# A change to a kernel

A Trainium2 kernel in Tile for eight cores. Each change is traced through the code before it is run; then its result is given, and at the end why.

## The inputs

From the reference program:

~~~python
D_MODEL = 1024
BATCH = 1
SEQ = 512
DEPTH = 1
N_Q_HEADS = 16
N_KV_HEADS = 2
HEAD_DIM = 64
Q_PER_KV = N_Q_HEADS // N_KV_HEADS
WINDOW = 128
BLOCK = 128
ROPE_THETA = 500000.0
ROPE_DIM = HEAD_DIM // 4
ATTN_W = N_Q_HEADS * HEAD_DIM
KV_W = N_KV_HEADS * HEAD_DIM
CONV_CH = D_MODEL
CONV_WIDTH = 31
D_FF = 2816
PLE_DIM = 256
EPS = 1e-6
NEG_INF = -1e30
SPLIT_SIZES = (ATTN_W, KV_W, KV_W, 2 * CONV_CH, 2 * D_MODEL)
D_IN = sum(SPLIT_SIZES)
kernel_name = "hybrid_swa_sink_conformer_conv_macaron_ple"
_drawn_inputs = setup_float32
def setup_float32(seed: int = 0) -> dict:
    key = jax.random.key(0)
    ks = jax.random.split(key, 32)
    def nrm(k, shape, scale):
        return jax.random.normal(k, shape, jnp.float32) * scale
    def gain(k, shape):
        return 1.0 + 0.05 * jax.random.normal(k, shape, jnp.float32)
    L = DEPTH
    return {
        "x": nrm(ks[0], (BATCH, SEQ, D_MODEL), 1.0),
        "p": nrm(ks[1], (DEPTH, BATCH, SEQ, PLE_DIM), 1.0),
        "ffn1_norm": gain(ks[2], (L, D_MODEL)),
        "ffn1_wgu": nrm(ks[3], (L, D_MODEL, 2 * D_FF), D_MODEL ** -0.5),
        "ffn1_wdown": nrm(ks[4], (L, D_FF, D_MODEL), D_FF ** -0.5),
        "mix_norm": gain(ks[5], (L, D_MODEL)),
        "w_in": nrm(ks[6], (L, D_MODEL, D_IN), D_MODEL ** -0.5),
        "q_norm": gain(ks[7], (L, HEAD_DIM)),
        "k_norm": gain(ks[8], (L, HEAD_DIM)),
        "sinks": nrm(ks[9], (L, N_Q_HEADS), 0.5),
        "attn_proj": nrm(ks[10], (L, ATTN_W, D_MODEL), ATTN_W ** -0.5),
        "dw_w": nrm(ks[11], (L, CONV_WIDTH, CONV_CH), CONV_WIDTH ** -0.5),
        "dw_b": nrm(ks[12], (L, CONV_CH), 0.02),
        "conv_ln_g": gain(ks[13], (L, CONV_CH)),
        "conv_ln_b": nrm(ks[14], (L, CONV_CH), 0.02),
        "conv_proj": nrm(ks[15], (L, CONV_CH, D_MODEL), CONV_CH ** -0.5),
        "w_out": nrm(ks[16], (L, D_MODEL, D_MODEL), D_MODEL ** -0.5),
        "ffn2_norm": gain(ks[17], (L, D_MODEL)),
        "ffn2_wgu": nrm(ks[18], (L, D_MODEL, 2 * D_FF), D_MODEL ** -0.5),
        "ffn2_wdown": nrm(ks[19], (L, D_FF, D_MODEL), D_FF ** -0.5),
        "ple_proj": nrm(ks[20], (L, PLE_DIM, D_MODEL), PLE_DIM ** -0.5),
        "ple_norm": gain(ks[21], (L, D_MODEL)),
        "ple_gate_norm": gain(ks[22], (L, D_MODEL)),
        "ple_gate_w": nrm(ks[23], (L, D_MODEL, D_MODEL), D_MODEL ** -0.5),
    }
def setup_float32(seed=0):
    import zlib
    import numpy as np
    out = dict(_drawn_inputs(seed))
    spreads = {}
    factors = {'ffn1_norm': 2.785,
     'mix_norm': 2.999,
     'q_norm': 8.0,
     'k_norm': 8.0,
     'sinks': 59.437,
     'dw_b': 4.876,
     'conv_ln_g': 3.26,
     'conv_ln_b': 8.0,
     'ffn2_norm': 3.318,
     'ple_gate_norm': 53.808,
     'ple_norm': 8.0}
    for name, (base, spread) in spreads.items():
        noise = np.random.default_rng([zlib.crc32(name.encode()), seed]).standard_normal(out[name].shape)
        drawn = base * np.exp(spread * noise) if base else spread * noise
        out[name] = __import__('jax').numpy.asarray(drawn.astype(out[name].dtype))
    for name, factor in factors.items():
        out[name] = (out[name] * factor).astype(out[name].dtype)
    return out
def setup_inputs():
    return {k: jnp.asarray(v).astype(jnp.bfloat16) for k, v in setup_float32(0).items()}
~~~

## The kernel

This version passes the check below. Parts that the changes do not touch are left out, as marked.

~~~python
import ml_dtypes
import numpy as np
import concourse.bass as bass
from concourse import mybir
BF = mybir.dt.bfloat16
F32 = mybir.dt.float32
FH = mybir.dt.float16
I32 = mybir.dt.int32
AF = mybir.ActivationFunctionType
OP = mybir.AluOpType
AX = mybir.AxisListType
NCORE = 8
S = 512
D = 1024
KB = 8
FF = 2816
FS = FF // NCORE
MB = [128, 128, 96]
NCH = 2
CT = S // NCH
TS = CT // NCORE
HT = TS // 2
EPS = 1e-6
NWARM = 10
NPE = (26, 23)
AW = ("core_a", "core_b", "hbm")
def input_shard_spec():
    return {
        "ffn1_wdown": (None, AW, None),
        "ffn2_wdown": (None, AW, None),
        "dw_w": (None, None, AW),
        "dw_b": (None, AW),
        "sinks": (None, AW),
    }
# ... lines 35 to 53 left out
def kernel(tc, ins, outs):
    nc = tc.nc
    out = outs[0]
    V, A, P, T = nc.vector, nc.scalar, nc.gpsimd, nc.tensor
# ... lines 58 to 68 left out
    ):
        def rx(name, shape, dt=FH):
            return [X.tile(shape, dt, name=f"{name}{h}") for h in range(NCH)]
# ... lines 72 to 75 left out
        r2 = [X.tile([128, NCORE, KB * TS], FH, name="r2_0")]
        r2h = [X.tile([128, NCORE, KB * TS // 2], FH, name=f"r2h{i}") for i in range(2)]
# ... lines 78 to 80 left out
        with tc.collective(replica_groups=[list(range(NCORE))], shared_outs=shared, sems=5 * NCH + 11) as cc:
            free_sems = list(cc.sems)
            def exch(dst, src, **kw):
                sem = free_sems.pop(0)
                inc = cc.remote_dma_broadcast_einops(dst[:], src[:], remote_sem=sem, **kw)
                cc.wait_inc(sem, inc, acquire=[dst[:]])
            def a2a(dst, src):
                exch(dst, src, rearrange="R p S f -> S p R f")
            def ag(dst, src):
                exch(dst, src, repeat="R p f -> S p R f")
            cb = W.tile([128, 640], BF, name="cb")
            cs = W.tile([128, 4, 2, 16], F32, name="cs")
            vecs = W.tile([80, 128], BF, name="vecs")
            g3b = W.tile([128, 3, 64], BF, name="g3b")
            snk = W.tile([128, 2], BF, name="snk")
            xw = X.tile([128, KB, D], BF, name="xw")
            xs = xw[:, 0:4, :]
            xnB = xw[:, 4:8, :].rearrange("p a (b s) -> p (a b) s", s=S)
            xnT = xnB.bitcast(FH)
            xo = X.tile([NCH * TS, D], BF, name="xo", tag="xoer")
            pown = X.tile([NCH * TS, 256], BF, name="pown")
            wgu1 = W.tile([128, KB, 2 * FS], BF, name="wgu1")
            wd1 = W.tile([128, 3, D], BF, name="wd1")
            wmx = W.tile([128, KB, 768], BF, name="wmx")
            wap = W.tile([128, KB, D], BF, name="wap")
            wcp = W.tile([128, KB, D], BF, name="wcp")
            wou = W.tile([128, KB, D], BF, name="wou")
            wgu2 = wgu1
            wd2 = wd1
            wpp = W.tile([128, 2, D], BF, name="wpp")
            wgt = xw
            warm = W.tile([128, 1], F32, name="warm")
# ... lines 113 to 115 left out
            v1 = W.tile([8, 128], BF, name="v1")
            A.dma_start(out=v1[:], in_=ins["ffn1_norm"][0, :].rearrange("(k p) -> k p", p=128))
            wz = X.tile([128, 128 + S], FH, name="kT")
            V.memset(wz[:], 0.0)
            def warmup(n):
                wp = PT.tile([128, 256], F32, name="wp", tag="tr")
                for _ in range(n):
                    T.matmul(wp[:], wz[:, 0:128], wz[:, 0:256], start=True, stop=True)
            warmup(NWARM)
            sy = nc.sync
            xr = ins["x"][0].rearrange("(t p) f -> p t f", p=128)
            for t in range(2):
                sy.dma_start(out=xs[:, t, :], in_=xr[:, t, :])
# ... lines 129 to 131 left out
            for nm, n in (("dw_b", 1), ("mix_norm", 8), ("ffn2_norm", 8), ("ple_gate_norm", 8),
                          ("ple_norm", 8), ("conv_ln_g", 8), ("conv_ln_b", 8)):
                P.dma_start(out=vecs[nrow:nrow + n, :], in_=ins[nm][0, :].rearrange("(k p) -> k p", p=128))
                vrow[nm] = nrow
                nrow += n
            vec_rows = nrow
            dww = W.tile([31, 128], BF, name="dww")
            P.dma_start(out=dww[:], in_=ins["dw_w"][0, :, :])
            P.dma_start(out=cb[:, 128:640], in_=cb_d[:, 128:640])
            P.dma_start(out=cs[:].rearrange("p a b c -> p (a b c)"), in_=cs_d[:, :])
            def hold(dma, ins_after):
                if ins_after is not None:
                    tc.add_manual_dep(dma.ins, ins_after.ins.name,
                                      mybir.DependencyInfo(mybir.DependencyClass.Sync, mybir.DependencyReason.DATA),
                                      reason="load after exchange")
            def load_gu(wt, src, after=None):
                v = src[0].rearrange("(k p) f -> p k f", p=128)
                for o in range(2):
                    for half in range(2):
                        hold(sy.dma_start(
                            out=wt[:, 4 * half:4 * half + 4, o * FS:(o + 1) * FS],
                            in_=v[:, 4 * half:4 * half + 4, bass.ds(pid * FS + o * FF, FS)]), after)
            def load_dn(wt, src, after=None):
                hold(sy.dma_start(out=wt[:, 0:2, :], in_=src[0, 0:256, :].rearrange("(i p) f -> p i f", p=128)), after)
                hold(sy.dma_start(out=wt[0:96, 2, :], in_=src[0, 256:352, :]), after)
            def load_sq(wt, src, ks, after=None):
                v = src[0].rearrange("(k p) f -> p k f", p=128)
                for k in ks:
                    hold(sy.dma_start(out=wt[:, k:k + 2, :], in_=v[:, k:k + 2, :]), after)
            load_gu(wgu1, ins["ffn1_wgu"])
            for t in range(2, 4):
                sy.dma_start(out=xs[:, t, :], in_=xr[:, t, :])
            load_dn(wd1, ins["ffn1_wdown"])
            for h in range(NCH):
                sy.dma_start(out=xo[h * TS:(h + 1) * TS, :], in_=ins["x"][0, bass.ds(pid * TS + h * CT, TS), :])
                sy.dma_start(out=pown[h * TS:(h + 1) * TS, :], in_=ins["p"][0, 0, bass.ds(pid * TS + h * CT, TS), :])
            vin = ins["w_in"][0].rearrange("(k p) f -> p k f", p=128)
            pk = pid // 4
            load_sq(wpp, ins["ple_proj"], (0,))
            def load_mx(parts, after=None):
                for c0, src0, n in parts:
                    hold(sy.dma_start(out=wmx[:, :, c0:c0 + n], in_=vin[:, :, bass.ds(src0, n)]), after)
            load_mx([(0, pid * 128, 128), (128, pk * 64 + 1024, 64), (192, pk * 64 + 1152, 64), (256, pid * 128 + 1280, 128)])
            late_mx = [(384, pid * 128 + 2304, 128), (512, pid * 256 + 3328, 256)]
# ... lines 176 to 178 left out
            identh = W.tile([128, 128], FH, name="identh")
            V.tensor_copy(identh[:], ident)
            ones = W.tile([128, 128], BF, name="ones")
            V.memset(ones[:], 1.0 / D)
            rmean = ones
            onef = W.tile([3, 128], BF, name="onef")
            epsf = W.tile([3, 64], BF, name="epsf")
            qT = X.tile([128, 2, 2, 128], FH, name="qT")
            def consts1a():
                for i, nm in enumerate(("q_norm", "q_norm", "k_norm")):
                    P.dma_start(out=g3b[:, i, :], in_=ins[nm][0, :].partition_broadcast(128))
            def consts1b():
                P.dma_start(out=snk[:], in_=ins["sinks"][0, :].partition_broadcast(128))
                P.dma_start(out=epsf[:], in_=eps_d[:, :])
            def consts1c():
                P.memset(onef[:], 1.0)
                P.memset(qT[:], 0.0)
            vt = W.tile([128, vec_rows], F32, name="vt")
            wdv = W.tile([128, 31], BF, name="wdv")
            wdf = W.tile([128, 31], F32, name="wdf")
            diag = W.tile([128, NPE[0], 128], BF, name="diag")
            def consts2():
                vt_p = PT.tile([128, 2, 128], BF, name="vt_p", tag="tr")
                T.transpose(vt_p[:, 0, 0:vec_rows], vecs[0:vec_rows, :], ident[0:vec_rows, 0:vec_rows])
                T.transpose(vt_p[:, 1, 0:31], dww[:], ident[0:31, 0:31])
                V.tensor_copy(vt[:], vt_p[:, 0, 0:vec_rows])
                V.tensor_scalar(wdv[:], vt_p[:, 1, 0:31], 0.5, None, OP.mult)
                V.tensor_copy(wdf[:], wdv[:])
                for j0 in range(0, NPE[0], 8):
                    j1 = min(NPE[0], j0 + 8)
                    P.tensor_tensor(
                        diag[:, j0:j1, :],
                        ident.unsqueeze(1).to_broadcast([128, j1 - j0, 128]),
                        wdv[:, j0:j1].unsqueeze(2).to_broadcast([128, j1 - j0, 128]), OP.mult)
            idf4 = W.tile([128, 128], FH, name="idf4")
            lnb = W.tile([128, 8], FH, name="lnb")
            gq = W.tile([128, 8], F32, name="gq")
            def vec(nm):
                return vt[:, vrow[nm]:vrow[nm] + 8]
            def bc(v, n):
                return v.unsqueeze(2).to_broadcast([128, v.shape[1], n])
            snf = W.tile([128, 2, 2], F32, name="snf")
            nsnf = W.tile([128, 2, 2], F32, name="nsnf")
            g3 = W.tile([128, 3, 64], F32, name="g3")
            def consts3():
                V.tensor_scalar(idf4[:], identh[:], 4.0, None, OP.mult)
                V.tensor_copy(lnb[:], vec("conv_ln_b"))
                V.tensor_scalar(gq[:], vec("ple_gate_norm"), 0.25, None, OP.mult)
                V.tensor_copy(snf[:], snk[:].unsqueeze(2).to_broadcast([128, 2, 2]))
                V.tensor_scalar(nsnf[:], snf[:], -1.0, None, OP.mult)
                V.tensor_scalar(g3[:, 0:2, :], g3b[:, 0:2, :], 0.125, None, OP.mult)
                V.tensor_copy(g3[:, 2, :], g3b[:, 2, :])
            vt1 = W.tile([128, 8], F32, name="vt1")
            def consts0():
                v1p = PT.tile([128, 8], BF, name="v1p", tag="tr")
                T.transpose(v1p[:], v1[:], ident[0:8, 0:8])
                V.tensor_copy(vt1[:], v1p[:])
            ub = X.tile([128, 30 + S], BF, name="ub")
            V.memset(ub[:, 0:30], 0.0)
            vs = X.tile([128, 5, 64], BF, name="vs")
            V.memset(vs[:, 0, :], 0.0)
            kT = wz
            def rsq_ops(ms, n, tag, out=None):
                y = Y.tile([128, n], F32, name="yy", tag="yy" + tag)
                a = Y.tile([128, n], F32, name="aa", tag="aa" + tag)
                t = Y.tile([128, n], F32, name="tt", tag="tt" + tag)
                out = y if out is None else out
                return out, [
                    lambda: V.tensor_scalar(y[:].bitcast(I32), ms.bitcast(I32), -0.5, float(0x5F3759DF), OP.mult, OP.add),
                    lambda: V.tensor_tensor(a[:], y[:], y[:], OP.mult),
                    lambda: V.tensor_tensor(t[:], a[:], ms, OP.mult),
                    lambda: V.tensor_scalar(a[:], t[:], 0.37524651, -1.25158828, OP.mult, OP.add),
                    lambda: V.tensor_tensor(a[:], a[:], t[:], OP.mult),
                    lambda: V.scalar_tensor_tensor(out[:], a[:], 1.87634259, y[:], OP.add, OP.mult)]
            def rsq(ms, n, tag, fill=(), out=None):
                out, ops = rsq_ops(ms, n, tag, out)
                fill = list(fill)
                for i, f in enumerate(ops):
                    f()
                    for g in fill[i:i + 1] if i < 4 else fill[i:] if i == 4 else ():
                        g()
                return out
            def addeps(ss, n, scale, tag):
                ms = Y.tile([128, n], F32, name="ms", tag="ms" + tag)
                V.tensor_scalar(ms[:], ss, scale, EPS, OP.mult, OP.add)
                return ms[:]
            def sumsq(sq, n, tag="sm"):
                pn = (PT if tag == "tr" else PS).tile([128, n], F32, name="pn", tag=tag)
                T.matmul(pn[:], onef[:], epsf[:, 0:n], start=True, stop=False)
                for k in range(KB):
                    T.matmul(pn[:], ones[:], sq[:, k, :], start=False, stop=(k == KB - 1))
                return pn[:]
            class Norm:
                def __init__(self, xT, nm, n):
                    self.xT, self.nm, self.n = xT, nm, n
                def sq(self, xg=None, eng=None, act=True):
                    n = self.n
                    self.q = Y.tile([128, KB, n], BF, name="sq", tag=f"sq{n}", bufs=2 if n == TS else 1)
                    if act == "V":
                        V.tensor_tensor(self.q[:], self.xT, self.xT, OP.mult)
                    elif act:
                        A.activation(self.q[:], self.xT, AF.Square)
                    if xg is None:
                        xg = Y.tile([128, KB, n], F32, name="xg", tag="k2" if n != TS else "k1", bufs=4 if n != TS else 5)
                    self.xg = xg
                    (eng or P).tensor_tensor(xg[:], self.xT, bc(vec(self.nm), n), OP.mult)
                    return self
                def mm(self, tag="sm"):
                    self.pn = sumsq(self.q, self.n, tag)
                    return self
                def rs_ops(self):
                    self.r, ops = rsq_ops(self.pn, self.n, f"r{self.n}")
                    self.rb = self.r[:].unsqueeze(1).to_broadcast([128, KB, self.n])
                    return ops
                def rs(self, fill=()):
                    self.r = rsq(self.pn, self.n, f"r{self.n}", fill)
                    self.rb = self.r[:].unsqueeze(1).to_broadcast([128, KB, self.n])
                    return self
                def out(self, outt):
                    return V.tensor_tensor(outt, self.xg[:], self.rb, OP.mult)
                def send(self, dst):
                    hs = Y.tile([128, KB * TS], FH, name="hs", tag="hs")
                    i = self.out(hs[:].rearrange("p (t k) -> p k t", k=KB))
                    ag(dst, hs)
                    return i
                def send2(self, dsts):
                    for c, dst in enumerate(dsts):
                        hs = Y.tile([128, KB * TS // 2], FH, name="hs", tag=f"hs{c}")
                        V.tensor_tensor(hs[:].rearrange("p (t k) -> p k t", k=4), self.xg[:, 4 * c:4 * c + 4], self.rb[:, 4 * c:4 * c + 4], OP.mult)
                        ag(dst, hs)
            xres = X.tile([128, NCH, KB, TS], F32, name="xres")
            xnd = {}
            def prepS(h):
                ss = Y.tile([128, 4], F32, name="ss", tag="ss")
                V.memset(ss[:, 2:3], 0.0)
                jk = [Y.tile([128, D], BF, name="jk", tag="k2", bufs=4) for _ in range(2)]
                sc = 1.0 / 32.0
                x1 = xs[:, 2 * h + 1, :]
                def second():
                    V.scalar_tensor_tensor(jk[1][:, 0:544], x1[:, 0:544], 1.0 / D, x1[:, 0:544], OP.mult, OP.mult, accum_out=ss[:, 1:2])
                    A.activation(jk[1][:, 544:D], x1[:, 544:D], AF.Square, scale=sc, accum_out=ss[:, 3:4])
                def fin(fill=()):
                    ms = Y.tile([128, 2], F32, name="ms", tag="msp")
                    V.scalar_tensor_tensor(ms[:], ss[:, 0:2], EPS, ss[:, 2:4], OP.add, OP.add)
                    rs = rsq(ms[:], 2, "p", fill)
                    for i in range(2):
                        dg = Y.tile([128, 128], FH, name="dgx", tag="dgx", bufs=2)
                        V.tensor_scalar(dg[:], identh[:], rs[:, i:i + 1], None, OP.mult)
                        xnd[2 * h + i] = dg
                return [lambda: A.activation(jk[0][:], xs[:, 2 * h, :], AF.Square, scale=sc, accum_out=ss[:, 0:1]), second, fin]
            def prepM(t, dg):
                pts = []
                for j in range(2):
                    pt = PM.tile([128, 4, 128], F32, name="pt", tag="mm")
                    for k in range(4):
                        T.matmul(pt[:, k, :], xs[:, t, 512 * j + 128 * k:512 * j + 128 * k + 128], dg, start=True, stop=True)
                    pts.append(pt)
                return pts
            def prepE(t, pts, xt):
                o = xt[:, :, 128 * t:128 * t + 128]
                V.tensor_tensor(o[:, 0:4], pts[0][:], bc(vt1[:, 0:4], 128), OP.mult)
                last = 3 if t % 2 == 0 else 4
                for k in range(last):
                    A.activation(o[:, 4 + k], pts[1][:, k], AF.Copy, scale=vt1[:, 4 + k:5 + k])
                return lambda: V.tensor_scalar(o[:, 7], pts[1][:, 3], vt1[:, 7:8], None, OP.mult)
            def prepR():
                pr = PT.tile([128, 2, 128], F32, name="prb", tag="tr")
                for t in range(2):
                    T.matmul(pr[:, t, :], ones[:], xnd[t][:], start=True, stop=True)
                rb0 = Y.tile([128, CT], F32, name="rb0", tag="k1", bufs=5)
                A.activation(rb0[:], pr[:].rearrange("p t q -> p (t q)"), AF.Copy, scale=float(D))
                xnd["rb"] = rb0
            def prep_own():
                pt = PT.tile([128, KB, NCH * TS], BF, name="pto", tag="tr")
                for k in range(KB):
                    T.transpose(pt[:, k, :], xo[:, 128 * k:128 * k + 128], ident[0:NCH * TS, 0:NCH * TS])
                A.copy(xres[:].rearrange("p h k t -> p k h t"), pt[:].rearrange("p k (h t) -> p k h t", h=NCH))
            ats = {}
            firsts = {}
            def first_of(*key):
                return firsts[key]
            def gu(key, wgu, rhs, i, mid=None, defer=False, mids={}):
                if i == 0:
                    ats[key] = Y.tile([128, 3, CT], FH, name="at", tag="at", bufs=2)
                at, m = ats[key], MB[i]
                pgs = []
                th = Y.tile([128, CT], F32, name="th", tag="th", bufs=3)
                for o in range(2):
                    pgs.append(PM.tile([128, CT], F32, name="pg", tag="mm"))
# ... lines 368 to 383 left out
            class GuRaw:
                def __init__(self, i):
                    key = ("a", 0)
                    if i == 0:
                        ats[key] = Y.tile([128, 3, CT], FH, name="at", tag="at", bufs=2)
                    self.at, self.i, self.m, self.pg = ats[key], i, MB[i], {}
                    self.th = Y.tile([128, CT], F32, name="th", tag="th", bufs=3)
                    self.ap = Y.tile([128, CT], F32, name="ap", tag="k1", bufs=5)
                def mm(self, o):
                    self.pg[o] = PM.tile([128, CT], F32, name="pg", tag="mm")
                    c = o * FS + self.i * 128
                    for k in range(KB):
                        mm = T.matmul(self.pg[o][0:self.m, :], wgu1[:, k, c:c + self.m], xnT[:, k, 0:CT], start=(k == 0), stop=(k == KB - 1))
                        firsts.setdefault(("a", 0), mm)
                def a(self):
                    V.tensor_tensor(self.ap[0:self.m, :], self.pg[0][0:self.m, :], xnd["rb"][0:self.m, :], OP.mult)
                def tanh(self):
                    A.activation(self.th[0:self.m, :], self.ap[0:self.m, :], AF.Tanh, scale=0.5)
                def silu(self):
                    V.scalar_tensor_tensor(self.th[0:self.m, :], self.th[0:self.m, :], 1.0, self.ap[0:self.m, :], OP.add, OP.mult)
                def r(self, eng=P):
                    eng.tensor_tensor(self.th[0:self.m, :], self.th[0:self.m, :], xnd["rb"][0:self.m, :], OP.mult)
                def fin(self):
                    V.tensor_tensor(self.at[0:self.m, self.i, :], self.th[0:self.m, :], self.pg[1][0:self.m, :], OP.mult)
            def parts_of(pds, mm, mid=None):
                (a0, _), (b0, _) = pds[0], pds[1]
                for f in (a0, b0):
                    mm(f, (0, 1))
                if mid is not None:
                    mid()
                for f0, f1 in pds:
                    for f in range(f0, f1):
                        mm(f, (2,) if f in (a0, b0) else (0, 1, 2))
                    yield f0
            def down(key, wd, rcv, mid=None):
                at = ats[key]
                snd = Y.tile([128, NCORE, KB * TS], FH, name="snd", tag="snd", bufs=2)
                sv = snd[:].rearrange("p r (f t) -> p f r t", t=TS)
                pd = {}
                def mm(f, ks):
                    b = f // 2
                    if b not in pd:
                        pd[b] = PM.tile([128, 2, CT], F32, name="pd", tag="mm")
                    for i in ks:
                        T.matmul(pd[b][:, f % 2, :], wd[0:MB[i], i, f * 128:f * 128 + 128], at[0:MB[i], i, :],
                                 start=(i == 0), stop=(i == 2))
                for f in parts_of([(f, f + 2) for f in range(0, KB, 2)], mm, mid):
                    src = pd[f // 2][:].rearrange("p j (r t) -> p j r t", t=TS)
                    if f == KB - 2:
                        V.tensor_copy(sv[:, f, :, :], src[:, 0])
                        last = A.copy(sv[:, f + 1, :, :], src[:, 1])
                    elif f % 4 == 0:
                        V.tensor_copy(sv[:, f:f + 2, :, :], src)
                    else:
                        A.copy(sv[:, f:f + 2, :, :], src)
                a2a(rcv, snd)
                return last
            def down_half(key, wd, rcv, hb):
                at = ats[key]
                snd = Y.tile([128, NCORE, KB * HT], FH, name="sndh", tag="snd", bufs=2)
# ... lines 444 to 446 left out
                def mm(f, ks):
                    f0, f1 = [p for p in pds if p[0] <= f < p[1]][0]
                    if f0 not in pd:
                        pd[f0] = PM.tile([128, f1 - f0, 128], F32, name="pdh", tag="mm")
                    for i in ks:
                        T.matmul(pd[f0][:, f - f0, :], wd[0:MB[i], i, 128 * f:128 * f + 128],
                                 at[0:MB[i], i, :].rearrange("p (r t) -> p r t", t=TS)[:, :, HT * hb:HT * hb + HT],
                                 start=(i == 0), stop=(i == 2))
                def ev(f0, f1, eng):
                    eng(sv[:, f0:f1], pd[f0][:].rearrange("p j (r t) -> p j r t", t=HT))
                for f0 in parts_of(pds, mm):
                    if f0 == 0:
                        ev(0, 4, A.copy)
                def fin():
                    ev(4, 6, V.tensor_copy)
                    ev(6, 8, A.copy)
                    a2a(rcv, snd)
                return fin
            def folds(rcv, h, eng=V):
                t1 = Y.tile([128, 4, KB * TS], FH, name="t1", tag="k2", bufs=4)
                t2 = Y.tile([128, 2, KB * TS], FH, name="t2", tag="k1", bufs=5)
                t3 = Y.tile([128, KB * TS], F32, name="t3", tag="k1", bufs=5)
                xv = xres[:, h].rearrange("p k t -> p (k t)")
                return [lambda: eng.tensor_tensor(t1[:], rcv[:, 0:4, :], rcv[:, 4:8, :], OP.add),
                        lambda: V.tensor_tensor(t2[:], t1[:, 0:2, :], t1[:, 2:4, :], OP.add),
                        lambda: V.tensor_tensor(t3[:], t2[:, 0, :], t2[:, 1, :], OP.add),
                        lambda: V.scalar_tensor_tensor(xv, t3[:], 0.25, xv, OP.mult, OP.add)]
            def fold(rcv, h):
                return [f() for f in folds(rcv, h)][0]
            def tail_fold(h):
                d = st[h]
                nrm = d["fn"] = Norm(None, "ple_gate_norm", TS)
                nrm.q = Y.tile([128, KB, TS], BF, name="sq", tag=f"sq{TS}", bufs=2)
                nrm.xg = Y.tile([128, KB, TS], BF, name="xgf", tag="xgf")
                parts = [(0, 0, KB), (1, 0, 4), (1, 4, KB)]
                pfs = []
                for hb, k0, k1 in parts:
                    pf = (PM if hb else PS).tile([128, k1 - k0, HT], F32, name="pf", tag="mm" if hb else "pc")
# ... lines 485 to 498 left out
                xh = d["xh"] = Y.tile([128, KB, TS], FH, name="xh", tag="sT")
                yield [lambda pf=pf, hb=hb, k0=k0, k1=k1: V.tensor_scalar(xh[:, k0:k1, HT * hb:HT * hb + HT], pf[:], 0.25, None, OP.mult)
                       for pf, (hb, k0, k1) in zip(pfs, parts)]
            def agv(g):
                return g[:].rearrange("p r (t k) -> p k (r t)", k=KB)
            st = [dict() for _ in range(NCH)]
            def mixA0(h):
                gv = agv(g1[h])
                ms_ = Y.tile([128, NCORE, 4 * TS], BF, name="msn", tag="k2", bufs=4)
                st[h].update(gv=gv, ms=ms_, mv=ms_[:].rearrange("p r (s t) -> p s r t", t=TS))
                pq = PM.tile([128, 2, CT], F32, name="pq", tag="mm")
                for t in range(2):
                    for k in range(KB):
                        mm_ = T.matmul(pq[:, t, :], gv[:, k, 128 * t:128 * t + 128], wmx[:, k, 0:256],
                                 start=(k == 0), stop=(k == KB - 1))
                        mm = mm_ if t == 0 and k == 0 else mm
                st[h]["pq"] = pq
                return mm
            def mixA1(h):
                pq = st[h]["pq"]
                sq = Y.tile([128, 2, 192], F32, name="sqq", tag="sqq")
                A.activation(sq[:], pq[:, :, 0:192], AF.Square)
                A.copy(vs[:, 1 + 2 * h:3 + 2 * h, :], pq[:, :, 192:256])
                ss = Y.tile([128, 6], F32, name="ssq", tag="ssq")
                zn = Y.tile([128, 2, 3, 64], F32, name="zn", tag="zn")
                st[h].update(zn=zn, ss=ss)
                return [lambda: V.tensor_reduce(ss[:].rearrange("p (a b) -> p a b", a=2), sq[:].rearrange("p a (b d) -> p a b d", d=64), AX.X, OP.add),
                        lambda: V.tensor_tensor(zn[:].rearrange("p a b d -> p a (b d)"), pq[:, :, 0:192],
                                                g3[:].rearrange("p b d -> p (b d)").unsqueeze(1).to_broadcast([128, 2, 192]), OP.mult)]
            def mixR(h):
                ms = addeps(st[h]["ss"][:], 6, 1.0 / 64, "q")
                st[h]["rs"], ops = rsq_ops(ms, 6, "q")
                return ops
            def mixB(h):
                zn, rs = st[h]["zn"], st[h]["rs"]
                zf = zn[:].rearrange("p a b d -> p (a b) d")
                qk = Y.tile([128, 2, 3, 64], FH, name="qk", tag="k1", bufs=5)
                qf = qk[:].rearrange("p a b d -> p (a b) d")
                zr = Y.tile([128, 2, 3, 16], F32, name="zr", tag="zr")
                ra = Y.tile([128, 2, 3, 16], F32, name="ra", tag="ra")
                rb = Y.tile([128, 2, 3, 16], F32, name="rb", tag="rb")
                cst = cs[:, 2 * h:2 * h + 2]
                def f_add():
                    V.tensor_tensor(qk[:, :, :, 0:16], ra[:], rb[:], OP.add)
                def f_rb(a_, b_):
                    V.tensor_tensor(rb[:, :, :, a_:a_ + 8], zr[:, :, :, b_:b_ + 8],
                                    cst[:, :, 1, a_:a_ + 8].unsqueeze(2).to_broadcast([128, 2, 3, 8]), OP.mult)
# ... lines 546 to 552 left out
            def mixU(h, o):
                gv = st[h]["gv"]
                if o == 0:
                    st[h]["pu"] = PM.tile([128, 2, CT], F32, name="pu", tag="mm")
                pu = st[h]["pu"]
                for k in range(KB):
                    mm = T.matmul(pu[:, o, :], wmx[:, k, 256 + 128 * o:384 + 128 * o], gv[:, k, :], start=(k == 0), stop=(k == KB - 1))
                return mm
            def mixU1(h):
                pu = st[h]["pu"]
                th = Y.tile([128, CT], F32, name="thu", tag="th", bufs=3)
                A.activation(th[:], pu[:, 1, :], AF.Tanh, scale=0.5)
                return lambda: V.scalar_tensor_tensor(ub[:, 30 + CT * h:30 + CT * h + CT], th[:], 1.0, pu[:, 0, :], OP.add, OP.mult)
            def mixG(h, o):
                gv, mv = st[h]["gv"], st[h]["mv"]
                pg = PM.tile([128, CT], F32, name="pgt", tag="mm")
                for k in range(KB):
                    T.matmul(pg[:], wmx[:, k, 512 + 128 * o:640 + 128 * o], gv[:, k, :], start=(k == 0), stop=(k == KB - 1))
                return lambda: A.activation(mv[:, 2 + o, :, :], pg[:].rearrange("p (r t) -> p r t", t=TS), AF.Tanh, scale=0.5)
            def mixT(h):
                qk = st[h]["qk"]
                pt = PT.tile([128, 4, 128], FH, name="pqk", tag="tr")
                for t in range(2):
                    T.transpose(pt[:, t, :], qk[:, t, 0:2, :].rearrange("p a d -> p (a d)"), identh[:])
                    for i in range(2):
                        T.transpose(pt[64 * i:64 * i + 64, 2 + t, :], qk[:, t, 2, :], identh[:], tile_position=(0, 64 * i))
                c0 = 128 + CT * h
                A.copy(kT[:, c0:c0 + CT].rearrange("p (t q) -> p t q", t=2), pt[:, 2:4, :])
                A.copy(qT[0:64, 0], pt[0:64, 0:2, :])
                return lambda: V.tensor_copy(qT[64:128, 1], pt[64:128, 0:2, :])
            def mixS(h, mid=None):
                mx = Y.tile([128, 2, 2], F32, name="mx", tag="mx")
                nm = Y.tile([128, 2, 2], F32, name="nm", tag="nm")
                es = Y.tile([128, 2, 2], F32, name="es", tag="es")
                ls = Y.tile([128, 2, 2], F32, name="ls", tag="ls")
                pr = Y.tile([128, 4, 256], BF, name="pr", tag="k2", bufs=4)
                pss = []
                for hd in range(2):
                    if hd and mid is not None:
                        mid()
                    ps = PM.tile([128, 2, 256], F32, name="ps", tag="mm")
# ... lines 594 to 598 left out
                def soft(hd):
                    def f_exp():
                        V.scalar_tensor_tensor(nm[:, hd, :], mx[:, hd, :], -1.0, nsnf[:, hd, :], OP.mult, OP.min)
                        for n in range(2):
                            A.activation(pr[:, 2 * hd + n, :], pss[hd][:, n, :], AF.Exp, bias=nm[:, hd, n:n + 1], accum_out=ls[:, hd, n:n + 1])
                    def f_es():
                        V.tensor_tensor(es[:, hd, :], snf[:, hd, :], nm[:, hd, :], OP.add)
                        A.activation(es[:, hd, :], es[:, hd, :], AF.Exp)
                    return [lambda: V.tensor_reduce(mx[:, hd, :], pss[hd][:], AX.X, OP.max), f_exp, f_es]
                st[h].update(ls=ls, es=es, pr=pr)
                return soft
            def conv(h, j0, j1=None):
# ... lines 611 to 613 left out
                if j0 == 0:
                    st[h]["pc"] = PS.tile([128, CT], F32, name="pc", tag="pc", bufs=1)
# ... lines 616 to 622 left out
            def convP(h, n, act=False):
                d = st[h]
                j = d.setdefault("cj", NPE[h])
                if j == NPE[h]:
                    d["cva"] = Y.tile([128, CT], F32, name="cva", tag="cva")
                    d["cvl"] = Y.tile([128, CT], FH, name="cvl", tag="cvl")
                for j in range(j, min(j + n, 31)):
                    src = ub[:, CT * h + j:CT * h + j + CT]
                    cvt = d["cva"] if j == NPE[h] else Y.tile([128, CT], FH, name="cvt", tag="cvt", bufs=2)
# ... lines 632 to 638 left out
            def mixP1(h, hd):
                d = st[h]
                ls, es = d["ls"], d["es"]
                if hd == 0:
                    d["rd"] = Y.tile([128, 2, 2], F32, name="rd", tag="rd")
                    d["dg"] = Y.tile([128, 4, 128], FH, name="dg", tag="k1", bufs=5)
                rd, dg = d["rd"], d["dg"]
                def f_dg(n):
                    V.tensor_scalar(dg[:, 2 * hd + n, :], identh[:], rd[:, hd, n:n + 1], None, OP.mult)
                return [lambda: V.tensor_tensor(ls[:, hd, :], ls[:, hd, :], es[:, hd, :], OP.add),
                        lambda: V.reciprocal(rd[:, hd, :], ls[:, hd, :]),
                        lambda: f_dg(0), lambda: f_dg(1)]
            def mixP2a(h, hd):
                d = st[h]
                pr, dg = d["pr"], d["dg"]
                if hd == 0:
                    d["pT"] = Y.tile([128, 8, 128], BF, name="pT", tag="k2", bufs=4)
                pp = d["pp", hd] = PM.tile([128, 4, 128], F32, name="pp", tag="mm")
                for i in range(2):
                    for b in range(2):
                        T.matmul(pp[:, 2 * i + b, :], pr[:, 2 * hd + i, 128 * b:128 * b + 128], dg[:, 2 * hd + i, :], start=True, stop=True)
            def mixP2b(h, hd):
                o, pp = st[h]["pT"][:, 4 * hd:4 * hd + 4, :], st[h]["pp", hd]
                if hd == 0 or h == 1:
                    A.copy(o, pp[:])
                else:
                    A.copy(o[:, 0:2], pp[:, 0:2, :])
                    V.tensor_copy(o[:, 2:4], pp[:, 2:4, :])
            def mixP3a(h, eng, mid=None):
                pT, mv, ms_ = st[h]["pT"], st[h]["mv"], st[h]["ms"]
                po = PT.tile([128, CT], F32, name="po", tag="tr")
                for hd in range(2):
                    if hd and mid is not None:
                        mid()
                    for n in range(2):
                        for b in range(2):
                            T.matmul(po[64 * hd:64 * hd + 64, 128 * n:128 * n + 128], vs[:, 2 * h + n + b, :],
                                     pT[:, 2 * (2 * hd + n) + b, :], start=(b == 0), stop=(b == 1))
                return lambda: eng(mv[:, 0, :, :], po[:].rearrange("p (r t) -> p r t", t=TS))
            def mixP3b(h):
                a2a(mr[h], st[h]["ms"])
            def sqmm(ps, w, rhs, fs=range(KB)):
                for f in fs:
                    for k in range(KB):
                        T.matmul(ps[:, f, :], w[:, k, 128 * f:128 * f + 128], rhs(k), start=(k == 0), stop=(k == KB - 1))
            def g4(ap):
                return ap.rearrange("p (r o) t -> p r o t", o=2)
            def postA(h):
                d = st[h]
                m = d["m"] = mr[h][:].rearrange("p r (s t) -> p r s t", t=TS)
                pn = PS.tile([128, TS], F32, name="pmu", tag="sm")
                for k in range(KB):
                    mm = T.matmul(pn[:], rmean[:], m[:, k, 1, :], start=(k == 0), stop=(k == KB - 1))
                mu = Y.tile([128, TS], FH, name="mu", tag="mu")
                yc = Y.tile([128, KB, TS], FH, name="yc", tag="k1", bufs=5)
                sq = Y.tile([128, KB, TS], BF, name="sqy", tag="sqy")
                yg = Y.tile([128, KB, TS], FH, name="yg", tag="k1", bufs=5)
                d.update(sq=sq, yg=yg)
                def f2():
                    V.tensor_tensor(yc[:], m[:, :, 1, :], mu[:].unsqueeze(1).to_broadcast([128, KB, TS]), OP.subtract)
                    A.activation(sq[:], yc[:], AF.Square)
                    P.tensor_tensor(yg[:], yc[:], bc(vec("conv_ln_g"), TS), OP.mult)
                return mm, [lambda: V.tensor_copy(mu[:], pn[:]), f2]
            def postB(h):
                d = st[h]
                d["pa"] = PM.tile([128, KB, TS], F32, name="pa", tag="mm")
                sqmm(d["pa"], wap, lambda k: d["m"][:, k, 0, :], range(6))
                postM(h)
                sqmm(d["pa"], wap, lambda k: d["m"][:, k, 0, :], range(6, KB))
                m1 = d["m1"] = Y.tile([128, KB, TS], BF, name="m1", tag="m1")
                return lambda: V.scalar_tensor_tensor(g4(m1[:]), d["m"][:, 0:4, 2:4, :], 1.0, g4(d["pa"][:]), OP.add, OP.mult)
            def postM(h):
                st[h]["pv"] = sumsq(st[h]["sq"], TS)
            def postV(h, fill=(), tail=None):
                d = st[h]
                yg = d["yg"]
                rs = rsq(d["pv"], TS, f"r{TS}", fill, Y.tile([128, TS], FH, name="rsv", tag="rsv"))
                V.tensor_tensor(yg[:], yg[:], rs[:].unsqueeze(1).to_broadcast([128, KB, TS]), OP.mult)
                V.tensor_tensor(yg[:], yg[:], bc(lnb[:], TS), OP.add)
                th = Y.tile([128, KB, TS], F32, name="thy", tag="k1", bufs=5)
                A.activation(th[:], yg[:], AF.Tanh, scale=0.5)
                if tail is not None:
                    tail()
                sT = d["sT"] = Y.tile([128, KB, TS], BF, name="sT", tag="sT")
                V.scalar_tensor_tensor(sT[:], th[:], 1.0, yg[:], OP.add, OP.mult)
            def postC(h):
                d = st[h]
                pcv = PM.tile([128, KB, TS], F32, name="pcv", tag="mm")
                sqmm(pcv, wcp, lambda k: d["sT"][:, k, :])
                m2 = Y.tile([128, KB, TS], F32, name="m2", tag="k1", bufs=5)
                V.scalar_tensor_tensor(g4(m2[:]), d["m"][:, 4:8, 2:4, :], 1.0, g4(pcv[:]), OP.add, OP.mult)
                mg = d["mg"] = Y.tile([128, KB, TS], BF, name="mg", tag="mg")
                V.scalar_tensor_tensor(mg[:], m2[:], 0.5, d["m1"][:], OP.mult, OP.add)
            def postX(h):
                px = PM.tile([128, KB, TS], F32, name="px", tag="mm")
                sqmm(px, wou, lambda k: st[h]["mg"][:, k, :])
                return lambda: V.scalar_tensor_tensor(xres[:, h], px[:], 0.5, xres[:, h], OP.mult, OP.add)
            eT = X.tile([128, KB, NCH * TS], F32, name="eT")
            pl = {}
            def ple1():
                n = NCH * TS
                pt = PT.tile([128, 2, n], BF, name="ptp", tag="tr")
                for k in range(2):
                    T.transpose(pt[:, k, :], pown[:, 128 * k:128 * k + 128], ident[0:n, 0:n])
                pl["t"] = Y.tile([128, 2, n], BF, name="pTt", tag="pTt")
                V.tensor_copy(pl["t"][:], pt[:])
            def ple2():
                n = NCH * TS
                pe = PM.tile([128, KB, n], F32, name="pe", tag="mm")
                for f in range(KB):
                    for k in range(2):
                        T.matmul(pe[:, f, :], wpp[:, k, 128 * f:128 * f + 128], pl["t"][:, k, :], start=(k == 0), stop=(k == 1))
                er = pl["er"] = X.tile([128, KB, n], F32, name="er", tag="xoer")
                A.copy(er[:], pe[:])
                pl["n"] = Norm(er[:], "ple_norm", n)
            def ple3():
                n = pl["n"].rs()
                V.scalar_tensor_tensor(eT[:], n.xg[:], 0.5, n.rb, OP.mult, OP.mult)
            def finS(h, eng):
                d = st[h]
                xgf = Y.tile([128, KB, TS], BF, name="xgf", tag="xgf")
                d["fn"] = Norm(xres[:, h], "ple_gate_norm", TS).sq(xgf, eng)
            def finM(h):
                d = st[h]
                d["pgg"] = []
                for c in range(2):
                    pg = PM.tile([128, 4, TS], F32, name="pgg", tag="mm")
                    for f in range(4):
                        for k in range(KB):
                            T.matmul(pg[:, f, :], wgt[:, k, 512 * c + 128 * f:512 * c + 128 * f + 128], d["fn"].xg[:, k, :],
                                     start=(k == 0), stop=(k == KB - 1))
                    d["pgg"].append(pg)
            def finB(h, c):
                d = st[h]
                rb = d["fn"].r[:].unsqueeze(1).to_broadcast([128, 4, TS])
                zf = Y.tile([128, 4, TS], F32, name="zgf", tag="zgf", bufs=2)
                z = Y.tile([128, 4, TS], FH, name="zg", tag="zg", bufs=2)
                V.tensor_tensor(zf[:], d["pgg"][c][:], rb, OP.mult)
                yield
                A.activation(zf[:], zf[:], AF.Tanh, scale=0.5)
                yield
                V.scalar_tensor_tensor(z[:], zf[:], 1.0, eT[:, 4 * c:4 * c + 4, TS * h:TS * h + TS], OP.add, OP.mult)
                d["ot", c] = z
            def finC(h, c):
                d = st[h]
                ot, xh, p0 = d["ot", c], d["xh"], 64 * c
                pt = PT.tile([128, 2, 128], F32, name="ptf", tag="tr")
                for k in range(4):
                    q = p0 + TS * (k // 2)
                    T.matmul(pt[q:q + TS, k % 2, :], xh[:, 4 * c + k, :], identh[:], start=True, stop=False, tile_position=(0, q))
                    T.matmul(pt[q:q + TS, k % 2, :], ot[:, k, :], identh[:], start=False, stop=True, tile_position=(0, q))
                fs = Y.tile([128, 256], BF, name="fs", tag="fs", bufs=2)
                d["fs", c] = fs
                eng = A.copy if c == 0 else V.tensor_copy
                return lambda: eng(fs[p0:p0 + 64, :], pt[p0:p0 + 64, :, :].rearrange("p a b -> p (a b)"))
            def finE(h, a, b):
                ag(frt[h][a:b, :, :], st[h]["fs", a // 64][a:b, :])
            def finD(h, a, eng):
                col = 8 * a
                eng.dma_start(out=out[0, CT * h:CT * h + CT, col:col + 256].rearrange("(r t) f -> t r f", t=TS),
                              in_=frt[h][a:a + TS, :, :])
            def xn(h):
                return lambda k: xnT[:, k, CT * h:CT * h + CT]
            ET = mybir.EngineType
            with tc.manual_schedule():
                gu1 = lambda h, i, **kw: gu(("a", h), wgu1, xn(h), i, **kw)
                nop = lambda: None
                run = lambda fs: [f() for f in fs]
                s0 = prepS(0)
                s0[0]()
                m0 = prepM(0, ident)
                consts0()
                m1 = prepM(1, ident)
                warmup(14)
                f = prepE(0, m0, xnT)
                s0[1]()
                prepE(1, m1, xnT)
                f()
                s0[2]()
                consts1a()
                consts1b()
                u0, u1, u2 = [GuRaw(i) for i in range(3)]
                u0.mm(0)
                u1.mm(0)
                prepR()
                s1 = prepS(1)
                s1[0]()
                u0.mm(1)
                u0.a()
                u1.mm(1)
                u1.a()
                u0.tanh()
                s1[1]()
                u1.tanh()
                u2.mm(0)
                def f_c():
                    u1.silu()
                    u1.r()
                def f_b():
                    u0.silu()
                    u0.r()
                s1[2]([nop, f_b, nop, f_c])
                u2.mm(1)
                u2.a()
                u2.tanh()
                u0.fin()
                consts1c()
                u1.fin()
                m2 = prepM(2, xnd[2][:])
                u2.silu()
                u2.r(V)
                f = prepE(2, m2, xnT)
                u2.fin()
                m3 = prepM(3, xnd[3][:])
                consts2()
                prepE(3, m3, xnT)
                f()
                i = down(("a", 0), wd1, r1[0], mid=prep_own)
                load_mx(late_mx, i)
                load_sq(wap, ins["attn_proj"], (0,), i)
                consts3()
                gu1(1, 0)
# ... lines 861 to 867 left out
                d = gu1(1, 2, mid=n0.mm, defer=True)
                n0.rs([nop, d[0], nop, nop, d[1]])
                i = n0.send(g1[0])
                load_sq(wap, ins["attn_proj"], (2,), i)
                i = down(("a", 1), wd1, r1[1])
                load_sq(wap, ins["attn_proj"], (4, 6), i)
                load_sq(wcp, ins["conv_proj"], (0, 2, 4, 6), i)
                fl = folds(r1[1], 1, P)
                ple2()
# ... lines 877 to 879 left out
                ssq, zn = mixA1(0)
                u1 = mixU1(0)
                fl[0]()
                ssq()
                R = mixR(0)
# ... lines 885 to 889 left out
                fb[1]()
                u1()
                run(fb[2:])
                run(fl[1:3])
# ... lines 894 to 903 left out
                sf = mixS(0, n1.mm)
                s0, s1, r = sf(0), sf(1), n1.rs_ops()
                s0[0]()
                s0[1]()
                r[0]()
                s0[2]()
                s1[0]()
                r[1]()
                s1[1]()
                r[2]()
                s1[2]()
                r[3]()
                p = mixP1(0, 0)
# ... lines 917 to 930 left out
                i = mixP3a(0, V.tensor_copy)()
                load_sq(wou, ins["w_out"], (0, 2, 4, 6), i)
                load_gu(wgu1, ins["ffn2_wgu"], i)
                load_dn(wd1, ins["ffn2_wdown"], i)
                mixP3b(0)
                mixA0(1)
# ... lines 937 to 941 left out
                R = mixR(1)
# ... lines 943 to 948 left out
                postV(0, [R[2], R[3], R[4], R[5], lambda: (fb[0](), fb[1]())], lambda: run(fb[2:]))
                u1 = mixU1(1)
                tg()
                tq = mixT(1)
                u1()
                tq()
                m1()
# ... lines 956 to 983 left out
                g2v = [[g[h][:].rearrange("p r (t k) -> p k (r t)", k=4) for g in g2] for h in range(NCH)]
                gu2 = lambda h, i, **kw: gu(("b", h), wgu1, lambda k: g2v[h][k // 4][:, k % 4, :], i, **kw)
                d = gu2(0, 0, defer=True)
                d[0]()
# ... lines 988 to 1009 left out
                xh = st[0]["xh"] = Y.tile([128, KB, TS], FH, name="xh", tag="m1")
                P.tensor_copy(xh[:], xres[:, 0])
                st[1]["xr"] = Y.tile([128, KB, TS], FH, name="xr", tag="mg")
# ... lines 1013 to 1056 left out
~~~

## The check

Each version is built for the chip and then run in the instruction-level simulator with its race detector on. The run must end, and the outputs must be finite and agree with the reference within bounds. A version can fail by a data race, a semaphore race, a deadlock, NaN or inf, wrong values, a read of memory that it has not written, or a refusal by the build. The simulator fills memory that was never written with NaN and refuses most reads of bytes that still belong to an earlier tile. Tile gives a tile its slot at its first write; tiles of one tag take their slots in the order in which the code first writes them, while other ready work may be reordered; a deadlock over slots is found when the kernel is built.

## Change 1, to the kernel above

~~~diff
--- before.py
+++ after.py
@@ -144,9 +144,9 @@
                     tc.add_manual_dep(dma.ins, ins_after.ins.name,
                                       mybir.DependencyInfo(mybir.DependencyClass.Sync, mybir.DependencyReason.DATA),
                                       reason="load after exchange")
-            def load_gu(wt, src, after=None):
+            def load_gu(wt, src, after=None, os=(0, 1)):
                 v = src[0].rearrange("(k p) f -> p k f", p=128)
-                for o in range(2):
+                for o in os:
                     for half in range(2):
                         hold(sy.dma_start(
                             out=wt[:, 4 * half:4 * half + 4, o * FS:(o + 1) * FS],
@@ -158,9 +158,10 @@
                 v = src[0].rearrange("(k p) f -> p k f", p=128)
                 for k in ks:
                     hold(sy.dma_start(out=wt[:, k:k + 2, :], in_=v[:, k:k + 2, :]), after)
-            load_gu(wgu1, ins["ffn1_wgu"])
+            load_gu(wgu1, ins["ffn1_wgu"], os=(0,))
             for t in range(2, 4):
                 sy.dma_start(out=xs[:, t, :], in_=xr[:, t, :])
+            load_gu(wgu1, ins["ffn1_wgu"], os=(1,))
             load_dn(wd1, ins["ffn1_wdown"])
             for h in range(NCH):
                 sy.dma_start(out=xo[h * TS:(h + 1) * TS, :], in_=ins["x"][0, bass.ds(pid * TS + h * CT, TS), :])
@@ -814,44 +815,47 @@
                 s0[1]()
                 prepE(1, m1, xnT)
                 f()
+                s1 = prepS(1)
+                s1[0]()
                 s0[2]()
                 consts1a()
                 consts1b()
+                s1[1]()
                 u0, u1, u2 = [GuRaw(i) for i in range(3)]
                 u0.mm(0)
                 u1.mm(0)
                 prepR()
-                s1 = prepS(1)
-                s1[0]()
+                u2.mm(0)
                 u0.mm(1)
-                u0.a()
-                u1.mm(1)
-                u1.a()
-                u0.tanh()
-                s1[1]()
-                u1.tanh()
-                u2.mm(0)
-                def f_c():
-                    u1.silu()
-                    u1.r()
-                def f_b():
+                def f0():
+                    u0.a()
+                    u0.tanh()
+                def f1():
+                    u1.a()
+                    u1.tanh()
+                def f2():
+                    u2.a()
+                    u2.tanh()
+                def f3():
                     u0.silu()
                     u0.r()
-                s1[2]([nop, f_b, nop, f_c])
+                s1[2]([f0, f1, f2, nop, f3])
+                u1.mm(1)
+                u1.silu()
+                u1.r()
                 u2.mm(1)
-                u2.a()
-                u2.tanh()
-                u0.fin()
-                consts1c()
-                u1.fin()
-                m2 = prepM(2, xnd[2][:])
                 u2.silu()
                 u2.r(V)
+                u0.fin()
+                u1.fin()
+                consts1c()
+                m2 = prepM(2, xnd[2][:])
                 f = prepE(2, m2, xnT)
                 u2.fin()
                 m3 = prepM(3, xnd[3][:])
+                f()
                 consts2()
-                prepE(3, m3, xnT)
+                f = prepE(3, m3, xnT)
                 f()
                 i = down(("a", 0), wd1, r1[0], mid=prep_own)
                 load_mx(late_mx, i)
~~~

### Trace

1. The hunks in order.
   - `load_gu` gains `os=(0, 1)`, which sets which column halves of `wt` are loaded.
   - The first load of `wgu1` is split: columns 0:352 before `xs[:, 2:4]`, columns 352:704 after it, all on the sync queue.
   - `s1 = prepS(1)` and `s1[0]()` move ahead of `s0[2]()`, and `s1[1]()` moves ahead of the `GuRaw` work. Touched: tag `ss`, tag `k2` (4 slots), `xs[:, 2]` and `xs[:, 3]`.
   - `u2.mm(0)` moves ahead of `u0.mm(1)`. The `a`/`tanh` calls go into the fill list of `s1[2]`, and `u1.mm(1)` follows it. Touched: PSUM tag `mm`, tags `th` (3) and `k1` (5).
   - `u0.fin()` and `u1.fin()` now follow `u2.r(V)`, and `consts1c` comes after both.
   - The pending `f()` of `prepE(2)` is called before `consts2()`, and the closure of `prepE(3)` is now kept and called.

2. `load_gu`. Default calls still run o = 0, 1. The new calls write `wt[:, 4*half:4*half+4, 0:352]` and then `[..., 352:704]`. Together they cover all of `wgu1`, with source offsets `pid*FS` and `pid*FS + 2816` as before. `u0.mm(0)`, `u1.mm(0)` and `u2.mm(0)` read c = 0, 128, 256 with widths 128, 128, 96, ending at 352, so they read only the first half. `mm(1)` starts at 352. Tile orders each read after the load's semaphore. The name `os` shadows nothing that is used here. This closes.

3. `xs[:, 2:4]`. The two loads were already issued on the sync queue before the schedule begins. `s1[0]` reads `xs[:, 2, :]` and `s1[1]` reads `xs[:, 3, :]`, so each has a writer. They do not touch `xw[:, 4:8]`, where `xnT` lies. No read of unwritten bytes arises here.

4. Tag `k2` has 4 slots. `jk` is first written in `s0[0]`, `s0[1]`, `s1[0]`, `s1[1]`: four tiles for four slots. No wait can fail there.

5. Tag `ss`. `prepS` does more than make closures. It runs `ss = Y.tile([128, 4], F32, name="ss", tag="ss")` and at once `V.memset(ss[:, 2:3], 0.0)`. So the call `prepS(1)` itself issues the first write of the second `ss`.
   - Before the change, `s0[2]()` came before `prepS(1)`. Its `V.scalar_tensor_tensor(ms[:], ss[:, 0:2], EPS, ss[:, 2:4], ...)` is the last read of the first `ss`, so the first `ss` was finished by then.
   - After the change, the memset of the second `ss` precedes that read on the Vector engine.
   - Question: are there two slots? The call names no `bufs`, so the default of `Y` applies, and the line opening the pool is left out.
   - The printed calls bear on it. `th` names `bufs=3`, and `at`, `snd`, `dgx`, `cvt`, `zgf`, `zg` and `fs` name `bufs=2`. These would be superfluous if 2 were the default. `sq` uses `bufs=2 if n == TS else 1`. The default is therefore very probably 1.

6. The single slot by hand. The slot is taken by `V.memset(ss0)` in `prepS(0)`.
   - Accessors of `ss0`: the Scalar accumulator of `s0[0]` in column 0, Vector column 1 and Scalar column 3 in `s0[1]`, and the Vector read in `s0[2]`. The release needs all of them.
   - New Vector order: memset `ss0`, `prepE(0)` and `s0[1]` work, `prepE(1)`, `f()`, memset `ss1`, then the read of `ss0` in `fin`.
   - Memset `ss1` waits for the release of `ss0`. That release waits for the read in `fin`, which stands behind the memset on the same engine.
   - Question: may the scheduler draw `fin` ahead? The stretch is inside `with tc.manual_schedule():`, whose name and whose hand interleaving point to the written order being kept. If it is kept, a later Vector instruction cannot overtake a blocked one. If the order is kept, the cycle cannot be broken.

7. The PSUM tag `mm`, since the new order holds three first products. `u0.mm(0)`, `u1.mm(0)`, `u2.mm(0)` and `u0.mm(1)` write four tiles, each at most one bank.
   - The next tile, `u1.mm(1)`, is written after `s1[2]`, whose fill runs `u0.a`, `u1.a` and `u2.a`. Three banks are freed by instructions written earlier.
   - `u2.mm(1)` takes another of these. `prepM(2)` needs two; one is left, and `u0.fin()` and `u1.fin()`, written before it, release two more. `prepM(3)` follows `prepE(2)` and `u2.fin()`.
   - With four or more banks every wait looks backward. The number of slots is not printed, but eight banks less `sm`, `pc` and `tr` leave room for four. No fault shows.

8. The fill of `s1[2]`. In `rsq`, i = 0, 1, 2, 3 run `f0`, `f1`, `f2`, `nop`, and i = 4 runs `f3`. `u0.a` reads `xnd["rb"]`, which `prepR` wrote, and `u0.silu` in `f3` follows `u0.tanh` in `f0`. `u1.silu` and `u2.silu` follow their own tanh. Every `fin` has its `mm(1)` and `r` before it. `k1` holds `rb0` and three `ap` tiles, four of five slots.

9. Tag `dgx` has 2 slots. `s1[2]` writes `xnd[2]` and `xnd[3]` into the slots of `xnd[0]` and `xnd[1]`, whose reader is the pair of matmuls in `prepR`. `prepR` is written before `s1[2]`, so the wait looks backward. The tags `msp` and `yyp` are used only inside `fin`, with `s0[2]` complete before `s1[2]`.

10. The end. `f()` of `prepE(2)` writes block 7 of t = 2, since `last` is 3 there. For t = 3, `last` is 4, so the new `f()` writes block 7 a second time with the same product `pts[1][:, 3]` times `vt1[:, 7:8]`. That costs time but changes no value, and Tile orders the two writes. `consts2` still follows `consts1c` and precedes `consts3`.

11. Weighing. Loads, PSUM, `k1`, `k2`, `dgx` and values close. The one fault is the first write of the second `ss` ahead of the last read of the first. It makes a slot cycle on Vector if `Y` gives a tag one slot and the written order is kept. Both are strongly suggested, though the pool line is not printed. The forecast is a deadlock over slots, found at build.

Verdict before the run: it deadlocks (chance of passing: 13 in 100).

### Result

The version deadlocked.

~~~text
concourse.bass_interp.DeadlockException: Deadlock detected!
Tile ss_277 (needed by I-278, InstMemset from kernel.py::314) is waiting for a slot of tag 'ss' (without tag= or offset=, a tile's tag is its name) of pool 'tmp' (bufs=1); all of that tag's slots are held by ss_222.
If the tiles on a line above must be live at the same time, raise bufs= for their tag or give some of them another tag.
Core 0, ins I-283, InstTensorScalarPtr from kernel.py::323 deadlocked waiting for instruction I-278, InstMemset from kernel.py::314 to start in instruction I-283
Core 0, ins I-287, InstTensorScalarPtr from kernel.py::248 deadlocked waiting for instruction I-283, InstTensorScalarPtr from kernel.py::323 to complete in instruction I-287
Core 0, ins I-288, InstTensorTensor from kernel.py::249 deadlocked waiting for instruction I-287, InstTensorScalarPtr from kernel.py::248 to complete in instruction I-288
Core 0, ins I-289, InstTensorTensor from kernel.py::250 deadlocked waiting for instruction I-288, InstTensorTensor from kernel.py::249 to complete in instruction I-289
Core 0, ins I-289, InstTensorTensor from kernel.py::250 deadlocked waiting for instruction I-283, InstTensorScalarPtr from kernel.py::323 to complete in instruction I-289
Core 0, ins I-290, InstTensorScalarPtr from kernel.py::251 deadlocked waiting for instruction I-289, InstTensorTensor from kernel.py::250 to complete in instruction I-290
Core 0, ins I-290, InstTensorScalarPtr from kernel.py::251 deadlocked waiting for instruction I-288, InstTensorTensor from kernel.py::249 to complete in instruction I-290
Core 0, ins I-291, InstTensorTensor from kernel.py::252 deadlocked waiting for instruction I-290, InstTensorScalarPtr from kernel.py::251 to complete in instruction I-291
Core 0, ins I-291, InstTensorTensor from kernel.py::252 deadlocked waiting for instruction I-289, InstTensorTensor from kernel.py::250 to complete in instruction I-291
Core 0, ins I-292, InstTensorScalarPtr from concourse/ke
~~~

## Trying a fix

Steps 5, 6 and 11 found this. The message settles what was inferred: pool `tmp` has bufs=1, `ss_277` of memset I-278 (line 314) waits on `ss_222`, and I-283 (line 323), its last reader, waits behind. Overlapping both `prepS` calls needs two `ss` slots.

~~~diff
--- before.py
+++ after.py
@@ -311,5 +311,5 @@
             xnd = {}
             def prepS(h):
-                ss = Y.tile([128, 4], F32, name="ss", tag="ss")
+                ss = Y.tile([128, 4], F32, name="ss", tag="ss", bufs=2)
                 V.memset(ss[:, 2:3], 0.0)
                 jk = [Y.tile([128, D], BF, name="jk", tag="k2", bufs=4) for _ in range(2)]
~~~

With a second slot the memset of the second `ss` waits for nothing, so `fin` of chunk 0 can start. The single-slot tags `msp`, `yyp`, `aap` and `ttp` are first written inside `fin`, still in order. The `mm` waits look backward with four slots, which the old order likely already needed. The new slot holds 16 bytes per partition before padding; SBUF space, whose total is not printed, is the main remaining risk and a small one. Chance of passing: 89 in 100.

The patched version passed the check.

The run confirms that two `ss` slots remove the cycle and that space, a guess at left-out lines like the `mm` count, suffices; the patched version was not run on a chip. The patch cures the fault for the check, adds no order, keeps every line of the change and gives up only one small slot. Another place to mend is the `f()` after `f = prepE(3, m3, xnT)`, which rewrites block 7 with the same values.

## Why change 1 failed

The deciding rule is the check's own: a tile takes its slot at its first write, and that write waits until a slot of its tag is free. `prepS` makes this write when it is called, outside the closures it returns. Before the change, `s0[2]()` stood ahead of `prepS(1)`, so the last read of the first `ss` was already written and one slot was enough.

On a chip. The build stops while the instructions are being ordered, so no program exists and nothing reaches a chip.

The trace in hindsight. Steps 5 and 6 decided it, and both hold.

Step 5 inferred the one-slot default from the explicit `bufs` elsewhere, because the pool line is left out; the message settles it with `bufs=1`. Step 6 inferred that the written order is kept under `tc.manual_schedule()`, and the reported waits agree. Step 7 rested on an unprinted count of `mm` slots. The patched version differs from the failing one only by `bufs=2` on `ss` and passes, so the check found no fault in the parts that steps 2 to 4 and 7 to 10 closed.

To carry over. When a helper that returns closures is called earlier, check which instructions its body issues at once. A first write there claims a slot. If all slots of the tag are held, it waits until one of the tiles holding them has had its last use, read or write, so that use must not itself have to wait for the new first write, as it does when it stands behind it on the same engine in a kept order.
